# A change to a kernel

A Trainium2 kernel in raw Bass. Each change is traced through the code before it is run; then its result is given, and at the end why.

## The inputs

From the reference program:

~~~python
D_MODEL = 1024
BATCH = 1
SEQ = 512
DEPTH = 2
DEC_BATCH = 8
DEC_SEQ = 4
PAST_LEN = 4096
PAGE_SIZE = 128
D_FF = 2816
ML_HEADS = 4
ML_DK = 128
ML_DV = D_MODEL // ML_HEADS
GLA_HEADS = 4
GLA_DK = 128
GLA_DV = D_MODEL // GLA_HEADS
GLA_RANK = 16
GLA_TAU = 16.0
LRU_WIDTH = D_MODEL
LRU_BLOCKS = 8
LRU_BW = LRU_WIDTH // LRU_BLOCKS
LRU_C = 8.0
CONV_W = 4
CHUNK = 64
N_BRANCH = 3
EPS = 1e-6
ML_QK = ML_HEADS * ML_DK
GLA_QK = GLA_HEADS * GLA_DK
SPLITS = (ML_QK, ML_QK, D_MODEL, D_MODEL, 2 * ML_HEADS, GLA_QK, GLA_QK, D_MODEL, D_MODEL, GLA_RANK, LRU_WIDTH, LRU_WIDTH, N_BRANCH * D_MODEL)
D_IN = ML_QK * 2 + D_MODEL * 2 + 2 * ML_HEADS + GLA_QK * 2 + D_MODEL * 2 + GLA_RANK + LRU_WIDTH * 2 + N_BRANCH * D_MODEL
kernel_name = 'hybrid_mlstm_gla_rglru_macaron_step'
F32 = jnp.float32
~~~

The reference program's inputs, by name, type and shape:

~~~text
x_prompt: float32 [1, 512, 1024]
x_sample: float32 [8, 4, 1024]
state_mlstm_C: float32 [2, 8, 4, 256, 128]
state_mlstm_n: float32 [2, 8, 4, 128]
state_mlstm_m: float32 [2, 8, 4]
state_gla_S: float32 [2, 8, 4, 128, 256]
state_lru_h: float32 [2, 8, 1024]
state_lru_conv: float32 [2, 8, 3, 1024]
norm_ffn1: float32 [2, 1024]
w_ffn1_in: float32 [2, 1024, 5632]
w_ffn1_out: float32 [2, 2816, 1024]
norm_mix: float32 [2, 1024]
w_in: float32 [2, 1024, 11288]
b_ml_if: float32 [2, 8]
g_ml_norm: float32 [2, 1024]
w_gla_lr2: float32 [2, 16, 512]
b_gla_gate: float32 [2, 512]
g_gla_norm: float32 [2, 1024]
w_conv: float32 [2, 4, 1024]
b_conv: float32 [2, 1024]
w_lru_a: float32 [2, 8, 128, 128]
b_lru_a: float32 [2, 1024]
w_lru_i: float32 [2, 8, 128, 128]
b_lru_i: float32 [2, 1024]
lru_lambda: float32 [2, 1024]
w_out: float32 [2, 1024, 1024]
norm_ffn2: float32 [2, 1024]
w_ffn2_in: float32 [2, 1024, 5632]
w_ffn2_out: float32 [2, 2816, 1024]
norm_final: float32 [1024]
~~~

## The kernel

This version passes the check below. Parts that the changes do not touch are left out, as marked.

~~~python
from contextlib import ExitStack
import concourse.bass as bass
from concourse import mybir
F32 = mybir.dt.float32
F32R = mybir.dt.float32r
I32 = mybir.dt.int32
ALU = mybir.AluOpType
ACT = mybir.ActivationFunctionType
ds = bass.ds
P = 128
D = 1024
KT = D // P
DEPTH = 2
T = 512
SEQS, TS = 8, 4
# ... lines 16 to 19 left out
HEADS = 4
DK = 128
DV = D // HEADS
# ... lines 23 to 26 left out
LEVELS = [64, 32, 16, 8, 4, 2, 1]
NL = len(LEVELS)
NLS = 2
FF_HALVES = [12, 10]
# ... lines 31 to 33 left out
FFN_TILES = 2 * sum(FF_HALVES) + 2 * KT
# ... lines 35 to 37 left out
GATE_TILES = 2
MIX_TILES = GATE_TILES + 2 * HEADS * HEAD_TILES + KT // 2 * LRU_TILES
OUT_BLOCKS, OUT_TILES = KT // 2, KT
# ... lines 41 to 44 left out
TILE_MIX = FFN_TILES
TILE_OUT = TILE_MIX + MIX_TILES
TILE_FFN2 = TILE_OUT + OUT_TILES
LAYER_TILES = TILE_FFN2 + FFN_TILES
V_MIX, V_FFN2, V_NEXT, V_GML, V_GGLA = 0, 8, 16, 24, 32
V_CONV, V_BCONV, V_BA, V_BI, V_LAM, V_BGLA = 40, 72, 80, 88, 96, 104
V_COLS = 108
V_FIRST = DEPTH * V_COLS
V_ALL = V_FIRST + KT
GATE_W = KT * P
# ... lines 55 to 61 left out
        self.eng, self.sem, self.ready, self.n = eng, sem, ready, 0
# ... lines 63 to 72 left out
    def link(self, ins):
        self.n += 1
        ins.then_inc(self.sem, 1)
        self.eng.wait_ge(self.sem, self.n)
CONST_LOADS = 9
def trunk(nc, x_T, w_up1, w_down1, w_mix, w_gates, w_o, w_up2, w_down2, vec, b_if, w_lr2, w_ra, w_ri, consts, level_masks,
          m0, c0, n0, s0, h0, conv0, o_y, o_pc, o_pm, o_ps, o_ph, o_pconv,
          o_sc, o_sn, o_sm, o_ss, o_sh, o_sconv, rows_dram):
    with ExitStack() as ctx:
        def sb(name, shape, dt=F32, where=ctx):
            return where.enter_context(nc.sbuf_tensor(name, shape, dt))
        def sem(name):
            return ctx.enter_context(nc.semaphore(name))
        x = sb("x", [P, KT, N])
        xh = sb("xh", [P, KT, N], F32R)
        xl = sb("xl", [P, KT, N], F32R)
# ... lines 89 to 92 left out
        V = sb("vectors", [P, V_ALL])
# ... lines 94 to 100 left out
        xg = sb("xg", [P, N])
# ... lines 102 to 107 left out
        masks = sb("masks", [P, NL, P], I32)
# ... lines 109 to 114 left out
        t8 = sb("t8", [P, SEQS])
# ... lines 116 to 119 left out
        gwh, gwl = (t[:, FF_HALVES[1]:FF_HALVES[0], :].rearrange("p t n -> p (t n)")[:, 0:GATE_W] for t in (hh, hl))
# ... lines 121 to 127 left out
        qT = sb("qT", [P, N], where=heads)
# ... lines 129 to 131 left out
        seven = sb("seven", [P, NL, N], where=heads)
# ... lines 133 to 151 left out
        lxs = sb("lxs", [P, 2, SEQS, TS + 3], where=lru)
        xc = sb("xc", [P, 2, N], where=lru)
        ii = sb("ii", [P, 2, N], where=lru)
        tt = sb("tt", [P, 2, N], where=lru)
# ... lines 156 to 160 left out
        cv0 = sb("cv0", [P, KT, SEQS, 3], where=lru)
# ... lines 162 to 165 left out
        lru.close()
        def psum(name, shape):
            return ctx.enter_context(nc.psum_tensor(name, shape, F32))
        pair = [psum("stream_a", [P, 2, 512]), psum("stream_b", [P, 2, 512])]
        Q = psum("mix", [P, 4, 512])
        const_loaded = sem("const_loaded")
        x_loaded = sem("x_loaded")
        vec_loaded = sem("vec_loaded")
        block_loaded = [sem("block_loaded_0"), sem("block_loaded_1")]
        split_done = sem("split_done")
        tile_done = sem("tile_done")
        tile_free = sem("tile_free")
# ... lines 178 to 183 stand in the diff
        c8_ready = sem("c8_ready")
        c8_in = sem("c8_in")
        gate_loaded = sem("gate_loaded")
# ... lines 187 to 210 left out
        l_vec, l_w = sem("l_vectors_loaded"), sem("l_weights_loaded")
# ... lines 212 to 214 left out
        m_ready = sem("m_ready")
# ... lines 216 to 219 left out
        glr = xg[64:80, :]
        kh, bc, eb = sq, acc, sd
        rr, aa = sd, (sq, xg)
        def halves(ap):
            return ap.rearrange("p (a b) -> p a b", a=2)
        def banks(p):
            return p[:, :, 0:HALF]
        block = ctx.enter_context(nc.Block())
        @block.sync
        def _(sp):
            sp.dma_start(V[:], vec).then_inc(vec_loaded, 16)
# ... lines 231 to 234 left out
            def ffn(L, first, w_up, w_down, gates=False):
                n = L * LAYER_BLOCKS + first
                up = down = 0
                for half, tiles in enumerate(FF_HALVES):
                    if gates and half == 1:
                        sp.dma_start(gstage[:], w_gates[L]).then_inc(gate_loaded, 16)
                    with sp.Fori(0, tiles // 2) as i:
                        for j in range(2):
                            load(i * 2 + (n + j), j, w_up[L, i * 2 + (up + j)])
                    n = n + tiles
                    up += tiles
                    with sp.Fori(0, KT // 2) as i:
                        for j in range(2):
                            load(i * 2 + (n + j), j, w_down[L, i * 2 + (down + j), :, 0:tiles * P])
                    n = n + KT
                    down += KT
            sp.wait_ge(init_done, 1)
            with sp.Fori(0, DEPTH) as L:
                ffn(L, 0, w_up1, w_down1, gates=True)
# ... lines 254 to 259 left out
                ffn(L, BLK_FFN2, w_up2, w_down2)
# ... lines 261 to 266 left out
        def _(pool):
# ... lines 268 to 273 left out
            def split(half_n, through, slot, width):
# ... lines 275 to 279 left out
                pool.tensor_tensor(wl[:, slot, 0:width], stage[:, slot, 0:width],
                                   wh[:, slot, 0:width].bitcast(F32), ALU.subtract).then_inc(split_done, 1)
            def run(L, first, blocks, width, first_tile, tiles_each, ahead, before=None):
                half = L * (LAYER_BLOCKS // 2) + first // 2
                t = L * LAYER_TILES + first_tile
                last = t if before is None else L * LAYER_TILES + before
# ... lines 286 to 292 left out
            def gate_weights(L, free):
                pool.wait_ge(gate_loaded, L * 16 + 16)
                pool.wait_ge(tile_done, L * LAYER_TILES + (free + 2))
                chain.restart()
                chain.link(pool.tensor_tensor(gwh, gstage[:], spread(zero_t[:], 1, GATE_W), ALU.add))
                pool.tensor_tensor(gwl, gstage[:], gwh.bitcast(F32), ALU.subtract).then_inc(gate_split, 1)
            def ffn(L, first, first_tile, ahead, gates=False):
                for half, tiles in enumerate(FF_HALVES):
                    run(L, first, tiles, 2 * D, first_tile, 2, ahead)
                    if gates and half == 1:
                        gate_weights(L, first_tile)
                    run(L, first + tiles, KT, tiles * P, first_tile + 2 * tiles, 1, 2)
                    ahead = 1
                    first += tiles + KT
                    first_tile += 2 * tiles + KT
            pool.wait_ge(init_done, 1)
            with pool.Fori(0, DEPTH) as L:
                ffn(L, 0, 0, 1, gates=True)
                run(L, BLK_MIX, MIX_BLOCKS, 2 * D, TILE_MIX + GATE_TILES, 2, 1, before=FFN_TILES)
                run(L, BLK_OUT, OUT_BLOCKS, 2 * D, TILE_OUT, 2, 2)
                ffn(L, BLK_FFN2, TILE_FFN2, 2)
            chain.end()
        @block.tensor
        def _(pe):
            def three_pass(out, lhs, rhs, first, last):
                (lh, ll), (rh, rl) = lhs, rhs
                for a, b, f, z in ((lh, rh, first, False), (ll, rh, False, False), (lh, rl, False, last)):
# ... lines 320 to 322 left out
                pe.wait_ge(split_done, n + 3)
            def tile(t, slot, k_tiles, width, col, act=(xh, xl), weights=(wh, wl), late=None, fresh=None,
                     count=1):
# ... lines 326 to 333 stand in the diff
                    mm = three_pass(lambda h: p[:, h, 0:HALF],
                                    [lambda h, w=w: w[:, c0_:c0_ + P] for w in weights],
                                    [lambda h, a=a: a[:, k, h * HALF:(h + 1) * HALF] for a in act],
                                    k == 0, k == k_tiles - 1)
                mm.then_inc(tile_done, count)
# ... lines 339 to 343 left out
            def ffn_in_block(L, n, t, j, norm=None):
                block_ready(n)
                tile(t, 0, KT, 2 * P, 0, weights=(wh[:, j], wl[:, j]), fresh=norm)
                if norm is not None:
                    pe.wait_ge(acc_ready, norm)
                    norm_squares().then_inc(norm_sum, 1)
                tile(t + 1, 1, KT, 2 * P, P, weights=(wh[:, j], wl[:, j]))
            def ffn(L, first, first_tile, h_base, norm):
                n = L * LAYER_BLOCKS + first
                t = L * LAYER_TILES + first_tile
                hd = L * (2 * sum(FF_HALVES)) + h_base
                for half, tiles in enumerate(FF_HALVES):
                    start = 0
                    if half == 0:
                        for j in range(2):
                            ffn_in_block(L, n + j, t + 2 * j, j, norm if j == 0 else None)
                        start = 1
                    with pe.Fori(start, tiles // 2) as i:
                        for j in range(2):
                            ffn_in_block(L, i * 2 + (n + j), i * 4 + (t + 2 * j), j)
                    n, t, hd = n + tiles, t + 2 * tiles, hd + tiles
# ... lines 365 to 373 stand in the diff
                    pe.wait_ge(tile_free, t + which + 1)
                    for c, tok in enumerate(starts):
                        out = pair[which][:, c // 2, c % 2 * DV:(c % 2 + 1) * DV]
                        for k in range(KT):
                            for a, b, f, z in ((xh, wh, k == 0, False), (xl, wh, False, False),
                                               (xh, wl, False, k == KT - 1)):
# ... lines 380 to 382 left out
            def pair_block(n, t, j, after_first=None):
                block_ready(n)
                tile(t, 0, KT, 2 * P, 0, weights=(wh[:, j], wl[:, j]))
                if after_first:
                    after_first()
# ... lines 388 to 394 stand in the diff
                for c in range(NC + 1):
                    tok = c * C if c < NC else N - C
# ... lines 397 to 413 left out
            def mlstm_head(L, i):
                B = L * HEADS + i
                n = L * LAYER_BLOCKS + i * HEAD_BLOCKS + BLK_MIX
                t = L * LAYER_TILES + i * HEAD_TILES + (TILE_MIX + GATE_TILES)
                taken = L * (8 * HEADS) + i * 4 + 1
# ... lines 419 to 425 stand in the diff
                for c in range(NC):
                    sl = slice(c * C, (c + 1) * C)
                    pe.matmul(Q[:, 0, sl], kT[:, sl], qT[:, sl], start=True, stop=True)
                for c in range(NC):
                    sl = slice(c * C, (c + 1) * C)
                    pe.transpose(Q[:, 1, sl], kT[:, sl], ident[:])
                sm = slice(T, N)
                pe.matmul(Q[0:NS, 2, 0:NS], kT[:, sm], qT[:, sm], start=True, stop=True)
# ... lines 434 to 444 left out
                def over_chunks(v):
                    vs = slice(v * P, (v + 1) * P)
                    for c in range(NC):
                        sl = slice(c * C, (c + 1) * C)
# ... lines 449 to 476 left out
            def gla_head(L, i):
                B = L * HEADS + i
                n = L * LAYER_BLOCKS + i * HEAD_BLOCKS + (BLK_MIX + HEADS * HEAD_BLOCKS)
                t = L * LAYER_TILES + i * HEAD_TILES + (TILE_MIX + GATE_TILES + HEADS * HEAD_TILES)
                pe.wait_ge(b_lr, B * 16 + 16)
                pe.wait_ge(root_done, L * (2 * HEADS) + HEADS + 1 + i)
                for h in range(2):
                    mm = pe.matmul(Q[:, h, 0:HALF], lr2[64:80, :], xg[64:80, h * HALF:(h + 1) * HALF],
# ... lines 485 to 489 left out
                sm = slice(T, N)
# ... lines 491 to 494 left out
                def scores():
                    pe.wait_ge(b_fac, B + 1)
                    for r in range(NL + 1):
                        q = ring(r)
                        for c in range(NC):
                            sl = slice(c * C, (c + 1) * C)
                            lhs, rhs = (kT[:, sl], qT[:, sl]) if r == 0 else (seven[:, r - 1, sl], seven[:, r - 1, sl])
                            mm = pe.matmul(Q[:, q, sl], lhs, rhs, start=True, stop=True)
                        mm.then_inc(b_ring, 1)
                    q = ring(NL + 1)
                    for c in range(NC):
                        sl = slice(c * C, (c + 1) * C)
                        mm = pe.transpose(Q[:, q, sl], kh[:, sl], ident[:])
                    mm.then_inc(b_ring, 1)
                    q = ring(NL + 2)
                    pe.transpose(Q[0:NS, q, P:2 * P], kh[:, sm], ident[:])
                    pe.matmul(Q[0:NS, q, 0:NS], kT[:, sm], qT[:, sm], start=True, stop=True)
                    for e in range(NLS):
                        lv = seven[:, NL - NLS + e, sm]
# ... lines 514 to 519 left out
                def outputs():
# ... lines 521 to 526 left out
                    for v in range(2):
                        vs = slice(v * P, (v + 1) * P)
                        for c in range(NC):
                            sl = slice(c * C, (c + 1) * C)
# ... lines 531 to 544 left out
            def lru_pair(L, i, j2):
                pr = L * (KT // 2) + i * 2 + j2
                n = L * LAYER_BLOCKS + i * 6 + (BLK_MIX + 2 * HEADS * HEAD_BLOCKS + 3 * j2)
                t = L * LAYER_TILES + i * 12 + (TILE_MIX + GATE_TILES + 2 * HEADS * HEAD_TILES + 6 * j2)
# ... lines 549 to 563 left out
            with pe.Fori(0, DEPTH) as L:
                ffn(L, 0, 0, 0, L * (3 * KT) + KT)
# ... lines 566 to 572 left out
                    lru_pair(L, i, 1)
                with pe.Fori(0, OUT_BLOCKS // 2) as i:
                    for j in range(2):
# ... lines 576 to 585 stand in the diff
        @block.scalar
# ... lines 587 to 593 stand in the diff
                act.dma_start(dst[:], consts[0:dst.shape[0], col:col + width]).then_inc(const_loaded, 16)
                col += width
            act.dma_start(masks[:], level_masks).then_inc(const_loaded, 16)
            act.dma_start(bif[:], b_if).then_inc(const_loaded, 16)
            act.dma_start(m0t[:], m0).then_inc(const_loaded, 16)
            def ln_1p_exp_neg_abs(dst, src, done):
# ... lines 600 to 607 stand in the diff
            act.wait_ge(const_loaded, 16 * CONST_LOADS)
            for l in range(DEPTH):
                ln_1p_exp_neg_abs(c8[:, l * KT:(l + 1) * KT],
                                  V[:, l * V_COLS + V_LAM:l * V_COLS + V_LAM + KT], c8_in)
            def norm_root(k, tokens_too=False):
                act.wait_ge(norm_sum, k + 1)
                if tokens_too:
                    act.activation(sdT[:], Q[:, 2, 0:NC + 1], ACT.Sqrt, bias=eps_t[:], scale=1.0 / D)
                act.activation(halves(sd[:]), banks(Q[:, 0:2]), ACT.Sqrt, bias=eps_t[:],
# ... lines 617 to 626 stand in the diff
                    with act.Fori(0, tiles // 2) as i:
                        for j in range(2):
                            tile_taken(i * 4 + (t + 2 * j))
                            act.activation(sg[:], gs[:], ACT.Silu).then_inc(silu_done, 1)
                    t = t + 2 * tiles
# ... lines 632 to 638 stand in the diff
                    tile_taken(t + v)
                    act.activation(Gm[:, v, :], tg[:], ACT.Sigmoid).then_inc(gate_act, 1)
                for v in range(2):
# ... lines 642 to 644 left out
            def head_root():
                act.activation(halves(hsq[:, 1, :]), banks(Q[:, 0:2]), ACT.Sqrt, bias=eps_t[:],
                               scale=1.0 / DV).then_inc(root_done, 1)
            def mlstm_head(L, i):
                B = L * HEADS + i
                t = L * LAYER_TILES + i * HEAD_TILES + (TILE_MIX + GATE_TILES)
                stored = L * (16 * STORES) + i * 48 + 32
                act.dma_start(RB.rearrange("p a b -> p (a b)"),
                              spread(rows_dram[ds(i, 1), :], 0, P)).then_inc(a_rows, 16)
# ... lines 654 to 660 left out
                for c in range(NC):
                    sl = slice(c * C, (c + 1) * C)
# ... lines 663 to 677 left out
            def gla_head(L, i, last=False):
                B = L * HEADS + i
                t = L * LAYER_TILES + i * HEAD_TILES + (TILE_MIX + GATE_TILES + HEADS * HEAD_TILES)
# ... lines 681 to 690 left out
                act.activation(seven[:, 0:NL - NLS, 0:T], seven[:, 0:NL - NLS, 0:T], ACT.Exp, scale=inv)
                act.activation(seven[:, NL - NLS:NL, :], seven[:, NL - NLS:NL, :], ACT.Exp, scale=inv)
                act.activation(eb[:], bc[:], ACT.Exp, scale=inv)
                act.activation(kh[:], kh[:], ACT.Exp, scale=inv).then_inc(b_exp, 1)
# ... lines 695 to 706 left out
            def lru_pair(L, i, j2):
                pr = L * (KT // 2) + i * 2 + j2
                t = L * LAYER_TILES + i * 12 + (TILE_MIX + GATE_TILES + 2 * HEADS * HEAD_TILES + 6 * j2)
                def gates(j):
                    k = pr * 2 + j
                    g = L * V_COLS + i * 4 + (2 * j2 + j)
                    act.wait_ge(l_ri, k + 1)
                    act.activation(halves(rr[:]), banks(Q[:, 0:2]), ACT.Sigmoid, bias=V[:, ds(g + V_BA, 1)])
                    act.activation(halves(ii[:, j]), banks(Q[:, 2:4]), ACT.Sigmoid,
                                   bias=V[:, ds(g + V_BI, 1)]).then_inc(l_sig, 1)
                    act.wait_ge(l_sig, k + 2)
                    c = L * KT + i * 4 + (2 * j2 + j)
                    act.activation(aa[j][:], rr[:], ACT.Exp, scale=c8[:, ds(c, 1)])
                    act.activation(tt[:, j], rr[:], ACT.Tanh, scale=nc8[:, ds(c, 1)]).then_inc(l_at, 1)
                    act.wait_ge(l_min, k + 1)
                    act.activation(tt[:, j], tt[:, j], ACT.Sqrt).then_inc(l_mult, 1)
# ... lines 723 to 727 left out
                gates(1)
                gelu(1)
                for v in range(2):
# ... lines 731 to 737 stand in the diff
                ln_1p_exp_neg_abs(merged[0:HEADS, 6, :], merged[0:HEADS, 5, :], gate_ln)
                act.wait_ge(rows_ready, L + 1)
                act.dma_start(rows_dram, merged[0:HEADS, 0:4, :].rearrange("h a b -> h (a b)")).then_inc(rows_stored, 16)
# ... lines 741 to 751 left out
                act.dma_start(h0t[:], h0[L]).then_inc(l_vec, 16)
                act.dma_start(cv0[:], conv0[L]).then_inc(l_vec, 16)
# ... lines 754 to 757 left out
                    lru_pair(L, i, 1)
                act.wait_ge(lru_done, L * (KT // 2) + KT // 2 + 1)
                for dst, src in ((o_ph[L], ph), (o_sh[L], sh), (o_pconv[L], pcv), (o_sconv[L], scv)):
# ... lines 761 to 768 stand in the diff
        def _(dve):
            chain = Chain(dve, dve_chain, init_done)
            link = chain.link
            tt_, ts_, stt = dve.tensor_tensor, dve.tensor_scalar, dve.scalar_tensor_tensor
            rs2 = halves(rstd[:])
            def tile_ready(t):
                dve.wait_ge(tile_done, t + 3)
            def take(t, slot, dst, scale=None):
                tile_ready(t)
                if scale is None:
                    ins = tt_(halves(dst), banks(pair[slot]), rs2, ALU.mult)
                else:
                    ins = stt(halves(dst), banks(pair[slot]), scale, rs2, ALU.mult, ALU.mult)
# ... lines 782 to 790 stand in the diff
            def residual(t, slot, m, scale):
                tile_ready(t)
                stt(halves(x[:, m, :]), banks(pair[slot]), scale, halves(x[:, m, :]),
                    ALU.mult, ALU.add).then_inc(tile_free, 1)
                dve.wait_ge(tile_free, t + 3)
# ... lines 796 to 802 left out
            def ffn(L, first_tile, h_base, norm, g_col):
                t = L * LAYER_TILES + first_tile
                hd = L * (2 * sum(FF_HALVES)) + h_base
                reciprocal_norm(norm)
                for half, tiles in enumerate(FF_HALVES):
                    with dve.Fori(0, tiles // 2) as i:
                        chain.restart()
                        for j in range(2):
                            tj = i * 4 + (t + 2 * j)
                            take(tj, 0, gs[:])
                            take(tj + 1, 1, us[:])
                            dve.wait_ge(silu_done, hd + i * 2 + (j + 1))
                            link(tt_(hp[:], sg[:], us[:], ALU.mult))
                            hi = hh[:, i * 2 + j, :]
                            link(dve.tensor_copy(hi, hp[:]))
                            tt_(hl[:, i * 2 + j, :], hp[:], hi.bitcast(F32), ALU.subtract).then_inc(h_done, 1)
                            dve.wait_ge(h_done, hd + i * 2 + (j + 1))
                    t, hd = t + 2 * tiles, hd + tiles
                    if half == 1:
                        clear_acc()
                    with dve.Fori(0, KT // 2) as i:
                        chain.restart()
                        for j in range(2):
                            residual(i * 2 + (t + j), j, i * 2 + j, 0.5)
                            if half == 1:
                                prepare(i * 2 + j, g_col + i * 2 + j, norm * KT + i * 2 + (KT + j))
                    t = t + KT
            dve.memset(t8[:], 0.0).then_inc(tile_free, 2)
            dve.wait_ge(tile_free, 2)
            dve.memset(t8[:], 0.0).then_inc(root_done, 1)
            dve.wait_ge(root_done, 1)
            dve.memset(t8[:], 0.0).then_inc(head_samples, 1)
            dve.wait_ge(head_samples, 1)
            dve.memset(t8[:], 0.0).then_inc(l_sig, 1)
            dve.wait_ge(l_sig, 1)
            dve.memset(t8[:], 0.0).then_inc(lru_done, 1)
# ... lines 839 to 845 stand in the diff
            for l in range(DEPTH):
                s_ = slice(l * KT, (l + 1) * KT)
                lam = V[:, l * V_COLS + V_LAM:l * V_COLS + V_LAM + KT]
                link(ts_(t8[:, 0:KT], lam, -1.0, 0.0, ALU.mult, ALU.max))
                link(tt_(t8[:, 0:KT], t8[:, 0:KT], c8[:, s_], ALU.add))
                link(ts_(c8[:, s_], t8[:, 0:KT], -8.0, None, ALU.mult))
                link(ts_(nc8[:, s_], t8[:, 0:KT], 8.0, None, ALU.mult))
# ... lines 853 to 862 stand in the diff
                link(stt(R[7], R[5], 0.0, R[6], ALU.min, ALU.subtract))
                link(dve.tensor_tensor_scan(R[5], reset[0:HEADS, :], R[7], 0.0, ALU.mult, ALU.add))
                link(tt_(R[3], R[4], R[5], ALU.subtract))
                m0_ = m0t[:, ds(L, 1), :].rearrange("p a s -> p (a s)")
                link(tt_(t8[0:HEADS, :], R[7][:, T:N:TS], m0_, ALU.add))
# ... lines 868 to 870 left out
                link(tt_(R[0][:, T:N:TS], R[4][:, T:N:TS], t8[0:HEADS, :], ALU.max))
                link(dve.tensor_tensor_scan(R[7], R[6], R[0], 0.0, ALU.add, ALU.max))
                link(ts_(R[2], R[7], -1.0, None, ALU.mult))
                link(tt_(R[0], R[5], R[7], ALU.subtract))
                link(dve.tensor_copy(R[1][:, 0:C], R[0][:, 0:C]))
                for c in range(1, NC):
                    link(ts_(R[1][:, c * C:(c + 1) * C], R[0][:, c * C:(c + 1) * C], R[7][:, c * C - 1:c * C],
# ... lines 878 to 885 left out
            def take_prompt_values(t):
                tile_ready(t)
                tt_(val[:, 0:NC, 0:DV], pair[0][:].rearrange("p a (b v) -> p (a b) v", b=2),
                    spread(rstdT[:, 0:NC].unsqueeze(2), 2, DV), ALU.mult).then_inc(tile_free, 1)
                dve.wait_ge(tile_free, t + 3)
            def take_sample_values(t):
                tile_ready(t)
                ts_(val[0:NS, NC, 0:DV], pair[1][C - NS:C, 0, 0:DV], rstdT[C - NS:C, NC:NC + 1], None,
                    ALU.mult).then_inc(tile_free, 1)
                dve.wait_ge(tile_free, t + 3)
            def take_gate(L, i, t, slot, v, acts, kind, g_col, between=None):
                take(t, slot, tg[:])
# ... lines 898 to 902 left out
                if kind == "branch":
                    link(stt(Gm[:, v, :], Gm[:, v, :], V[:, ds(g_col, 1)], tg[:], ALU.mult, ALU.mult))
            def states(c_, width, dec, b_of, up, done, base):
# ... lines 906 to 909 left out
                else:
                    ins = stt(Cst[:, c_, 0:width], Cst[:, c_ - 1, 0:width], dec(c_), src, ALU.mult, ALU.add)
                ins.then_inc(done, 1)
                dve.wait_ge(done, base + (c_ + 1))
            def sample_states(decay, pair_, b_, updated, B, number):
                dve.wait_ge(updated, B * 4 + (pair_ + 1))
                for e in range(2):
                    s_ = 2 * pair_ + e
                    k = T + s_ * TS + TS - 1
                    ins = stt(CS[:, s_, :], CS[:, s_, :], decay[:, k:k + 1], Q[:, b_, e * DV:(e + 1) * DV],
                              ALU.mult, ALU.add)
                ins.then_inc(head_samples, 1)
                dve.wait_ge(head_samples, number * 4 + (pair_ + 2))
# ... lines 923 to 926 left out
            def merge_head(i, first, number, done=None):
                dve.wait_ge(root_done, number + 2)
                link(dve.reciprocal(hsq[:, 1, :], hsq[:, 1, :]))
                r = spread(hsq[:, 1, :].unsqueeze(1), 1, 2)
                mo_ = merged[:, ds(i * 2, 2), :]
                if first:
                    link(tt_(mo_, Hh[:], r, ALU.mult))
                else:
                    link(tt_(Hh[:], Hh[:], r, ALU.mult))
                    ins = tt_(mo_, mo_, Hh[:], ALU.add)
                    if done is None:
                        link(ins)
                    else:
                        ins.then_inc(done, 1)
            def mlstm_head(L, i, first=False):
                B = L * HEADS + i
                number = L * (2 * HEADS) + i
                t = L * LAYER_TILES + i * HEAD_TILES + (TILE_MIX + GATE_TILES)
                acts = L * (8 * HEADS) + i * 4
                gcol = L * V_COLS + i * 2 + V_GML
                chain.restart()
                take(t, 0, qT[:])
                take(t + 1, 1, kT[:], DK ** -0.5)
                dve.wait_ge(a_si, B + 1)
                link(tt_(qs[:], qT[:], SI, ALU.mult))
# ... lines 952 to 963 left out
                link(tt_(Kw[:], Q[:, 1, :].rearrange("p (c t) -> p c t", c=NC),
                         spread(exv[:, :, C - 1:C], 2, P), ALU.mult))
# ... lines 966 to 979 stand in the diff
                    link(stt(tg[:, sl], den, -1.0, EM[:, sl], ALU.mult, ALU.max))
                    link(tt_(tg[:, sl], tg[:, sl], den, ALU.max))
# ... lines 982 to 991 left out
                for v in range(2):
                    ins = stt(halves(Hh[:, v, :]), banks(Q[:, 0:2]), -1.0 / DV, halves(Hh[:, v, :]), ALU.mult, ALU.add)
                ins.then_inc(a_hc, 1)
                sample_states(SI, 0, 2, a_us, B, number)
                sample_states(SI, 1, 3, a_us, B, number)
# ... lines 997 to 999 left out
                sample_states(SI, 2, 2, a_us, B, number)
                sample_states(SI, 3, 3, a_us, B, number)
            def gla_head(L, i, first=False):
                B = L * HEADS + i
                number = L * (2 * HEADS) + i + HEADS
                t = L * LAYER_TILES + i * HEAD_TILES + (TILE_MIX + GATE_TILES + HEADS * HEAD_TILES)
                acts = L * (8 * HEADS) + i * 4 + 4 * HEADS
                gcol = L * V_COLS + i * 2 + V_GGLA
                chain.restart()
                dve.wait_ge(b_z, B + 1)
# ... lines 1010 to 1021 stand in the diff
                    ev = seven[:, l, 0:m_].rearrange("p (n a h) -> p n a h", a=2, h=h_)
                    mid = spread(bv[:, :, 0, h_ - 1:h_], 2, h_)
                    tt_(ev[:, :, 1, :], bv[:, :, 1, :], mid, ALU.subtract)
                    ins = tt_(ev[:, :, 0, :], mid, bv[:, :, 0, :], ALU.subtract)
# ... lines 1026 to 1028 left out
                tt_(kh[:, 0:T].rearrange("p (c t) -> p c t", c=NC), spread(bp[:, :, C - 1:C], 2, C), bp, ALU.subtract)
                tt_(kh[:, T:N].rearrange("p (c t) -> p c t", c=SEQS), spread(bs[:, :, TS - 1:TS], 2, TS), bs,
                    ALU.subtract).then_inc(b_diff, 1)
                take(t + 1, 1, kT[:])
                dve.wait_ge(b_exp, B + 1)
                for l in range(NL):
                    if l == NL // 2:
                        take_prompt_values(t + 2)
                    h_ = LEVELS[l]
                    m_ = N if l >= NL - NLS else T
                    ev = seven[:, l, 0:m_].rearrange("p (n a h) -> p n a h", a=2, h=h_)
                    for a, src in ((1, qT), (0, kT)):
                        sv = src[:, 0:m_].rearrange("p (n a h) -> p n a h", a=2, h=h_)
                        tt_(ev[:, :, a, :], ev[:, :, a, :], sv[:, :, a, :], ALU.mult)
                tt_(qs[:], qT[:], eb[:], ALU.mult)
                link(tt_(kh[:], kh[:], kT[:], ALU.mult))
                take_sample_values(t + 3)
                dve.memset(t8[:], 0.0).then_inc(b_fac, 1)
# ... lines 1047 to 1060 left out
                for r in range(NL + 1):
# ... lines 1062 to 1067 left out
                for e in range(NLS):
                    link(dve.copy_predicated(As, masks[0:NS, NL - NLS + e, 0:NS], Q[0:NS, 1, (e + 1) * NS:(e + 2) * NS]))
# ... lines 1070 to 1074 left out
                merge_head(HEADS - 1 if first else i - 1, first, number - 1)
# ... lines 1076 to 1079 left out
                sample_states(eb, 0, 3, b_us, B, number)
                square_sum(b_sq, B, b_sqs)
                take_gate(L, i, t + 7, 1, 1, acts + 3, "branch", gcol + 1,
                          between=lambda: (sample_states(eb, 1, 2, b_us, B, number),
                                           sample_states(eb, 2, 3, b_us, B, number)))
                sample_states(eb, 3, 2, b_us, B, number)
                link(tt_(Hh[:], Hh[:], Gm[:], ALU.mult))
            def lru_pair(L, i, j2):
                pr = L * (KT // 2) + i * 2 + j2
                t = L * LAYER_TILES + i * 12 + (TILE_MIX + GATE_TILES + 2 * HEADS * HEAD_TILES + 6 * j2)
                chain.restart()
                def at(j):
                    return i * 4 + (2 * j2 + j)
                def take_x(j):
# ... lines 1094 to 1104 stand in the diff
                    w = [V[:, ds(col + (V_CONV + KT * a), 1)] for a in range(4)]
                    b = V[:, ds(col + V_BCONV, 1)]
                    ts_(xc[:, j, 0:T], lxp[:, j, 0:T], w[0], b, ALU.mult, ALU.add)
                    link(ts_(xs, lxs[:, j, :, 0:TS], w[0], b, ALU.mult, ALU.add))
                    for a in range(1, 4):
                        stt(xc[:, j, 0:T], lxp[:, j, a:a + T], w[a], xc[:, j, 0:T], ALU.mult, ALU.add)
                        ins = stt(xs, lxs[:, j, :, a:a + TS], w[a], xs, ALU.mult, ALU.add)
# ... lines 1112 to 1114 left out
                    dve.tensor_copy(pcv[:, at(j), :], lxp[:, j, T:T + 3])
                    dve.tensor_copy(scv[:, at(j), :, :], lxs[:, j, :, TS:TS + 3])
                def recur(j):
# ... lines 1118 to 1120 left out
                    stt(tt[:, j], hseq[:, j, :], 1.0, tt[:, j], ALU.add, ALU.mult).then_inc(l_min, 1)
                    link(tt_(ii[:, j], ii[:, j], xc[:, j, :], ALU.mult))
                    dve.wait_ge(l_mult, k + 1)
                    link(dve.memset(tt[:, j, 0:1], 1.0))
                    link(tt_(ii[:, j], ii[:, j], tt[:, j], ALU.mult))
                    starts = slice(T, N, TS)
                    link(tt_(t8[:], aa[j][:, starts], h0t[:, at(j), :], ALU.mult))
                    link(tt_(ii[:, j, starts], ii[:, j, starts], t8[:], ALU.add))
                    link(dve.memset(aa[j][:, starts], 0.0))
                    link(dve.tensor_tensor_scan(hseq[:, j, :], aa[j][:], ii[:, j], 0.0, ALU.mult, ALU.add))
                    dve.tensor_copy(ph[:, ds(at(j), 1)], hseq[:, j, T - 1:T])
                    link(dve.tensor_copy(sh[:, at(j), :], hseq[:, j, T + TS - 1:N:TS]))
                def take_y(v):
                    take(t + 2 + v, v, lyg[:, v, :])
                take_x(0)
                conv(0)
                take_x(1)
                conv(1)
# ... lines 1139 to 1147 stand in the diff
                    link(tt_(tt[:, v], tt[:, v], merged[:, at(v), :], ALU.add))
                    link(dve.tensor_copy(mh[:, at(v), :], tt[:, v]))
                    tt_(ml[:, at(v), :], tt[:, v], mh[:, at(v), :].bitcast(F32), ALU.subtract).then_inc(m_ready, 1)
                    dve.wait_ge(m_ready, pr * 2 + (v + 1))
                dve.memset(t8[:], 0.0).then_inc(lru_done, 1)
# ... lines 1153 to 1158 stand in the diff
                dve.wait_ge(rows_ready, L + 1)
                chain.restart()
                link(dve.memset(val[:, :, DV:DV + P], 1.0))
                mlstm_head(L, 0, first=True)
# ... lines 1163 to 1165 left out
                gla_head(L, 0, first=True)
                chain.hold()
                with dve.Fori(1, HEADS) as i:
                    gla_head(L, i)
# ... lines 1170 to 1176 stand in the diff
                    lru_pair(L, i, 1)
                clear_acc()
                with dve.Fori(0, KT // 2) as i:
                    chain.restart()
                    for j in range(2):
                        residual(L * LAYER_TILES + i * 2 + (TILE_OUT + j), j, i * 2 + j, 1.0)
                        prepare(i * 2 + j, L * V_COLS + i * 2 + (V_FFN2 + j), L * (3 * KT) + i * 2 + (2 * KT + j))
                dve.wait_ge(state_stored, L * (16 * STORES) + 16 * STORES)
                ffn(L, TILE_FFN2, sum(FF_HALVES), L * 3 + 2, L * V_COLS + V_NEXT)
            reciprocal_norm(3 * DEPTH)
            chain.end()
            for m in range(KT):
                g = (DEPTH - 1) * V_COLS + V_NEXT + m
                stt(x[:, m, :], x[:, m, :], V[:, g:g + 1], rstd[:], ALU.mult, ALU.mult).then_inc(y_ready, 1)
def _layout(inputs):
# ... lines 1192 to 1196 left out
    out["x_T"] = xs.T.reshape(KT, P, N).transpose(1, 0, 2)
# ... lines 1198 to 1200 left out
    def down(w):
        w = w.reshape(DEPTH, FF // P, P, KT, P).transpose(0, 3, 2, 1, 4)
        b = np.zeros((DEPTH, 2 * KT, P, FF_HALVES[0] * P), f)
        first = 0
        for h, n in enumerate(FF_HALVES):
            b[:, h * KT:(h + 1) * KT, :, 0:n * P] = w[:, :, :, first:first + n].reshape(DEPTH, KT, P, n * P)
            first += n
# ... lines 1208 to 1213 left out
    qk, g8, r16 = HEADS * DK, 2 * HEADS, a["w_gla_lr2"].shape[1]
# ... lines 1215 to 1217 left out
    for q, k, v, o, br in ((mq, mk, mv, mo, 0), (gq, gk, gv, gg, 1)):
        for h in range(HEADS):
            c1, c2 = slice(h * DK, (h + 1) * DK), slice(h * DV, (h + 1) * DV)
            order += [q[..., c1], k[..., c1], v[..., c2], o[..., c2], mg[..., br * D + h * DV:br * D + (h + 1) * DV]]
    for j in range(KT // 2):
        c2 = slice(j * 2 * P, (j + 1) * 2 * P)
# ... lines 1224 to 1238 left out
    out["w_lr2"] = a["w_gla_lr2"].reshape(DEPTH, r16, HEADS, DK).transpose(0, 2, 1, 3)
# ... lines 1240 to 1295 left out
~~~

## The check

Each version is built for the chip and then run in the instruction-level simulator with its race detector on. The run must end, and the outputs must be finite and agree with the reference within bounds. A version can fail by a data race, a semaphore race, a deadlock, NaN or inf, wrong values, a read of memory that it has not written, or a refusal by the build. The simulator fills memory that was never written with NaN and refuses most reads of bytes that still belong to an earlier tile.

## Change 1, to the kernel above

~~~diff
--- before.py
+++ after.py
@@ -178,6 +178,7 @@
         silu_done = sem("silu_done")
         h_done = sem("h_done")
         sq_ready = sem("sq_ready")
+        xh_ready = sem("xh_ready")
         acc_ready = sem("acc_ready")
         norm_sum = sem("norm_sum")
         sd_ready = sem("sd_ready")
@@ -326,8 +327,8 @@
                 p = pair[slot]
                 pe.wait_ge(tile_free, t + 1)
                 for k in range(k_tiles):
-                    if late and k == k_tiles - 1:
-                        late()
+                    if late and k >= k_tiles - 2:
+                        late(k_tiles - 1 - k)
                     if fresh is not None:
                         pe.wait_ge(acc_ready, fresh - (k_tiles - 1 - k))
                     c0_ = k * width + col
@@ -365,9 +366,8 @@
                     with pe.Fori(0, KT // 2) as i:
                         for j in range(2):
                             block_ready(i * 2 + (n + j))
-                            pe.wait_ge(h_done, hd - 1)
                             tile(i * 2 + (t + j), j, tiles, P, 0, act=(hh, hl), weights=(wh[:, j], wl[:, j]),
-                                 late=lambda: pe.wait_ge(h_done, hd))
+                                 late=lambda left: pe.wait_ge(h_done, hd - left))
                     n, t = n + KT, t + KT
             def value_tiles(t, j):
                 for which, starts in enumerate(([c * C for c in range(NC)], [N - C])):
@@ -388,7 +388,7 @@
                 tile(t + 1, 1, KT, 2 * P, P, weights=(wh[:, j], wl[:, j]))
             def gate_block(L):
                 pe.wait_ge(gate_split, L + 1)
-                tile(L * LAYER_TILES + TILE_MIX, 0, KT, P, 0, weights=(gwh, gwl), count=GATE_TILES,
+                tile(L * LAYER_TILES + (TILE_MIX + 1), 1, KT, P, 0, weights=(gwh, gwl), count=GATE_TILES,
                      fresh=L * (3 * KT) + 2 * KT)
                 pe.wait_ge(acc_ready, L * (3 * KT) + 2 * KT)
                 norm_squares()
@@ -419,7 +419,7 @@
                 pair_block(n, t, 0)
                 block_ready(n + 1)
                 value_tiles(t + 2, 1)
-                pe.wait_ge(tile_free, t + 6)
+                pe.wait_ge(tile_free, t + 4)
                 pe.wait_ge(a_rows, B * 16 + 16)
                 pe.wait_ge(root_done, L * (2 * HEADS) + i + 1)
                 pe.wait_ge(head_samples, taken)
@@ -576,10 +576,9 @@
                         n = L * LAYER_BLOCKS + i * 2 + (BLK_OUT + j)
                         t = L * LAYER_TILES + i * 4 + (TILE_OUT + 2 * j)
                         block_ready(n)
-                        pe.wait_ge(m_ready, L * KT + (KT - 1))
                         for e in range(2):
                             tile(t + e, e, KT, 2 * P, e * P, act=(mh, ml), weights=(wh[:, j], wl[:, j]),
-                                 late=lambda: pe.wait_ge(m_ready, L * KT + KT))
+                                 late=lambda left: pe.wait_ge(m_ready, L * KT + (KT - left)))
                 ffn(L, BLK_FFN2, TILE_FFN2, sum(FF_HALVES), L * (3 * KT) + 3 * KT)
             pe.wait_ge(acc_ready, DEPTH * 3 * KT + KT)
             norm_squares().then_inc(norm_sum, 1)
@@ -587,7 +586,9 @@
         def _(act):
             chain = Chain(act, act_chain, init_done)
             act.wait_ge(init_done, 1)
-            act.dma_start(x[:], x_T).then_inc(x_loaded, 16)
+            act.wait_ge(vec_loaded, 16)
+            for k in range(0, KT, KT // 2):
+                act.dma_start(x[:, k:k + KT // 2, :], x_T[:, k:k + KT // 2, :]).then_inc(x_loaded, 16)
             col = 0
             for dst in (ident, ones, neg_p, neg_s, seqm, reset):
                 width = dst.shape[1]
@@ -600,8 +601,12 @@
                 chain.link(act.activation(dst, src, ACT.Abs))
                 chain.link(act.activation(dst, dst, ACT.Exp, scale=-1.0))
                 act.activation(dst, dst, ACT.Ln, bias=one_t[0:dst.shape[0], :]).then_inc(done, 1)
-            act.wait_ge(x_loaded, 16)
+            def high_part(m, g_col):
+                act.activation(xh[:, m, :], x[:, m, :], ACT.Copy, scale=V[:, ds(g_col, 1)]).then_inc(xh_ready, 1)
+            act.wait_ge(vec_loaded, 16)
             for m in range(KT):
+                act.wait_ge(x_loaded, 16 * (m // (KT // 2)) + 16)
+                high_part(m, V_FIRST + m)
                 if m:
                     act.wait_ge(acc_ready, m)
                 act.activation(sq[:], x[:, m, :], ACT.Square).then_inc(sq_ready, 1)
@@ -617,10 +622,11 @@
                                scale=1.0 / D).then_inc(sd_ready, 1)
             def tile_taken(t):
                 act.wait_ge(tile_free, t + 3)
-            def squares(t, m):
+            def squares(t, m, g_col):
                 tile_taken(t)
+                high_part(m, g_col)
                 act.activation(sq[:], x[:, m, :], ACT.Square).then_inc(sq_ready, 1)
-            def ffn(L, first_tile, norm):
+            def ffn(L, first_tile, norm, g_col):
                 t = L * LAYER_TILES + first_tile
                 norm_root(norm)
                 for half, tiles in enumerate(FF_HALVES):
@@ -632,7 +638,7 @@
                     if half == 1:
                         with act.Fori(0, KT // 2) as i:
                             for j in range(2):
-                                squares(i * 2 + (t + j), i * 2 + j)
+                                squares(i * 2 + (t + j), i * 2 + j, g_col + i * 2 + j)
                     t = t + KT
             def gate_tiles(t):
                 for v in range(2):
@@ -731,7 +737,7 @@
                     tile_taken(t + 4 + v)
                     act.activation(tt[:, v], tt[:, v], ACT.Sigmoid).then_inc(l_act, 1)
             with act.Fori(0, DEPTH) as L:
-                ffn(L, 0, L * 3)
+                ffn(L, 0, L * 3, L * V_COLS + V_MIX)
                 norm_root(L * 3 + 1, tokens_too=True)
                 chain.restart()
                 act.wait_ge(gate_in, L + 1)
@@ -761,8 +767,9 @@
                     act.dma_start(dst, src[:]).then_inc(state_stored, 16)
                 with act.Fori(0, KT // 2) as i:
                     for j in range(2):
-                        squares(L * LAYER_TILES + i * 2 + (TILE_OUT + j), i * 2 + j)
-                ffn(L, TILE_FFN2, L * 3 + 2)
+                        squares(L * LAYER_TILES + i * 2 + (TILE_OUT + j), i * 2 + j,
+                                L * V_COLS + i * 2 + (V_FFN2 + j))
+                ffn(L, TILE_FFN2, L * 3 + 2, L * V_COLS + V_NEXT)
             chain.end()
             norm_root(3 * DEPTH)
         @block.vector
@@ -782,9 +789,8 @@
                 ins.then_inc(tile_free, 1)
                 dve.wait_ge(tile_free, t + 3)
             def prepare(m, g_col, n_sq):
-                link(ts_(xg[:], x[:, m, :], V[:, ds(g_col, 1)], None, ALU.mult))
-                link(dve.tensor_copy(xh[:, m, :], xg[:]))
-                tt_(xl[:, m, :], xg[:], xh[:, m, :].bitcast(F32), ALU.subtract)
+                dve.wait_ge(xh_ready, n_sq + 1)
+                stt(xl[:, m, :], x[:, m, :], V[:, ds(g_col, 1)], xh[:, m, :].bitcast(F32), ALU.mult, ALU.subtract)
                 dve.wait_ge(sq_ready, n_sq + 1)
                 tt_(acc[:], acc[:], sq[:], ALU.add).then_inc(acc_ready, 1)
                 dve.wait_ge(acc_ready, n_sq + 1)
@@ -839,7 +845,6 @@
             dve.wait_ge(lru_done, 1)
             clear_acc()
             dve.wait_ge(vec_loaded, 16)
-            dve.wait_ge(x_loaded, 16)
             for m in range(KT):
                 prepare(m, V_FIRST + m, m)
             dve.wait_ge(c8_in, DEPTH)
@@ -853,10 +858,10 @@
             def gate_rows(L):
                 R = [merged[0:HEADS, r, :] for r in range(KT)]
                 tile_ready(L * LAYER_TILES + (TILE_MIX + 1))
-                g = banks(pair[0])
+                g = banks(pair[1])
                 link(tt_(halves(R[4]), g[0:HEADS], rs2[0:HEADS], ALU.mult))
                 link(tt_(halves(R[5]), g[32:32 + HEADS], rs2[32:32 + HEADS], ALU.mult))
-                tt_(halves(glr), g[64:80], rs2[64:80], ALU.mult).then_inc(tile_free, GATE_TILES)
+                tt_(halves(glr), g[64:80], rs2[64:80], ALU.mult).then_inc(tile_free, 1)
                 link(ts_(R[4], R[4], bif[:, ds(L, 1), 0], None, ALU.add))
                 ts_(R[5], R[5], bif[:, ds(L, 1), 1], None, ALU.add).then_inc(gate_in, 1)
                 dve.wait_ge(gate_ln, L + 1)
@@ -966,14 +971,14 @@
                 link(dve.tensor_copy(Kts[:], Q[0:NS, 2, NS:NS + P]))
                 tt_(Kws[:], spread(Kts[:].unsqueeze(1), 1, SEQS),
                     spread(Ex[0:NS, T + TS - 1:N:TS].unsqueeze(2), 2, P), ALU.mult).then_inc(a_kw, 1)
-                if not first:
-                    merge_head(i - 1, True, number - 1)
                 dve.wait_ge(a_cs, B * 32 + 32)
                 link(tt_(qn[:].rearrange("p (s t) -> p s t", t=TS), qs[:, T:N].rearrange("p (s t) -> p s t", t=TS),
                          spread(nS[:, 0, :].unsqueeze(2), 2, TS), ALU.mult))
                 take_gate(L, i, t + 4, 0, 0, acts, "sigmoid", None)
                 for c in range(NC):
                     states(c, DV + P, lambda c: SI[:, c * C + C - 1:(c + 1) * C], lambda c: c, a_u, a_c, B * NC)
+                if not first:
+                    merge_head(i - 1, True, number - 1)
                 take_gate(L, i, t + 5, 1, 1, acts + 1, "sigmoid", None)
                 dve.wait_ge(a_den, B + 1)
                 for sl, den in ((slice(0, T), Q[:, 2, :]), (slice(T, N), Q[:, 3, 2 * NS:3 * NS])):
@@ -1010,12 +1015,11 @@
                 z, l_, la = seven[:, 0, :], seven[:, 1, :], seven[:, 2, :]
                 ts_(halves(z), banks(Q[:, 0:2]), V[:, ds(L * V_COLS + i + V_BGLA, 1)], None,
                     ALU.add).then_inc(b_zin, 1)
+                take(t, 0, qT[:], DK ** -0.5)
                 dve.wait_ge(b_ln, B + 1)
                 link(stt(la, z, 0.0, l_, ALU.min, ALU.subtract))
                 link(dve.tensor_tensor_scan(bc[:], reset[:], la, 0.0, ALU.mult, ALU.add))
                 for l in range(NL):
-                    if l == NL // 2:
-                        take(t, 0, qT[:], DK ** -0.5)
                     h_ = LEVELS[l]
                     m_ = N if l >= NL - NLS else T
                     bv = bc[:, 0:m_].rearrange("p (n a h) -> p n a h", a=2, h=h_)
@@ -1094,11 +1098,12 @@
                     tile_ready(t + j)
                     tt_(lxp[:, j, 3:3 + HALF], pair[j][:, 0, 0:HALF], rstd[:, 0:HALF], ALU.mult)
                     tt_(lxp[:, j, 3 + HALF:3 + T], pair[j][:, 1, 0:T - HALF], rstd[:, HALF:T], ALU.mult)
-                    dve.tensor_copy(lxs[:, j, :, 0:3], cv0[:, at(j), :, :])
                     tt_(lxs[:, j, :, 3:3 + TS],
                         pair[j][:, 1, T - HALF:HALF].rearrange("p (s t) -> p s t", t=TS),
                         rstd[:, T:N].rearrange("p (s t) -> p s t", t=TS), ALU.mult).then_inc(tile_free, 1)
                     dve.wait_ge(tile_free, t + (j + 3))
+                    dve.wait_ge(l_vec, L * 32 + 32)
+                    dve.tensor_copy(lxs[:, j, :, 0:3], cv0[:, at(j), :, :])
                 def conv(j):
                     col = L * V_COLS + i * 4 + (2 * j2 + j)
                     xs = xc[:, j, T:N].rearrange("p (s t) -> p s t", t=TS)
@@ -1139,9 +1144,11 @@
                 take_y(0)
                 recur(0)
                 take_y(1)
+                take(t + 4, 0, tt[:, 0])
                 recur(1)
                 for v in range(2):
-                    take(t + 4 + v, v, tt[:, v])
+                    if v:
+                        take(t + 5, 1, tt[:, 1])
                     dve.wait_ge(l_act, pr * 4 + (3 + v))
                     link(tt_(tt[:, v], tt[:, v], lyg[:, v, :], ALU.mult))
                     link(tt_(tt[:, v], tt[:, v], hseq[:, v, :], ALU.mult))
@@ -1153,6 +1160,8 @@
                 dve.wait_ge(lru_done, pr + 2)
             with dve.Fori(0, DEPTH) as L:
                 ffn(L, 0, 0, L * 3, L * V_COLS + V_MIX)
+                dve.memset(t8[:], 0.0).then_inc(tile_free, 1)
+                dve.wait_ge(tile_free, L * LAYER_TILES + (TILE_MIX + 3))
                 reciprocal_norm(L * 3 + 1)
                 link(dve.reciprocal(rstdT[:], sdT[:]))
                 gate_rows(L)
@@ -1170,7 +1179,6 @@
                 chain.restart()
                 merge_head(HEADS - 1, False, L * (2 * HEADS) + (2 * HEADS - 1), heads_done)
                 dve.wait_ge(heads_done, L + 1)
-                dve.wait_ge(l_vec, L * 32 + 32)
                 link(dve.memset(lxp[:, :, 0:3], 0.0))
                 with dve.Fori(0, KT // 4) as i:
                     lru_pair(L, i, 0)
~~~

### Trace

1. Inventory, in diff order.
- New semaphore `xh_ready`.
- `tile`: `late` is called at the last two k steps with the count left.
- FFN down: the up-front `h_done` wait moves into `late`.
- Gate tile: slot 0 to slot 1, tile `TILE_MIX + 1`.
- mLSTM PE wait `tile_free`: t+6 to t+4.
- OUT tiles: the `m_ready` wait moves into `late`.
- ACT loads `x` in two DMAs on `x_loaded`, after `vec_loaded`.
- ACT writes `xh` by `high_part`, and waits for 16 then 32 on `x_loaded`.
- `squares` and `ffn` on ACT gain `g_col`.
- `prepare` on DVE is one `stt` into `xl`; the DVE wait on `x_loaded` goes.
- `gate_rows` reads `pair[1]` and releases 1; a memset after ffn releases 1.
- mLSTM `merge_head` moves behind `states`; GLA `take(t, 0, qT)` moves up.
- `take_x`: the `cv0` copy and the `l_vec` wait move to the end.
- LRU `take(t + 4)` moves before `recur(1)`; the global `l_vec` wait goes.

2. FFN down: who covers k = 0 to tiles-3 now that the wait at hd-1 is gone? Down tile t waits `tile_free >= t + 1`, with base 2, so tiles through t-2 are released. Tile t-2 is the gate half of the last hidden index. DVE takes it after `dve.wait_ge(h_done, ...)` for the index before, so `h_done = hd-1` already held. With 12 tiles, k=10 waits hd-1 and k=11 waits hd. The `tile_free` wait orders the rest.

3. Gate tile: do the counts meet? After FFN1, `tile_free` is 2+TILE_MIX per layer base. PE waits (TILE_MIX+1)+1 = TILE_MIX+2, which frees both slots. The memset makes it TILE_MIX+3, exactly the DVE wait. `gate_rows` makes TILE_MIX+4. Head tile TILE_MIX+2 in slot 0 needs TILE_MIX+3; the next, in slot 1, needs TILE_MIX+4, which comes after the read of `pair[1]`. `tile_done` rises by 2, so `tile_ready(TILE_MIX + 1)`, at TILE_MIX+4, is met.

4. mLSTM wait t+4: `take(t)` and `take(t+1)` bring `tile_free` to t+4, so `qT` and `kT` are written before the score matmuls. The waits before the matmuls that read `val` are in lines left out; nothing is concluded on them.

5. OUT tiles: `mh` indices 0 to 5 have no `m_ready` wait of their own. The first OUT tile, slot 0, needs the last pair's tile t+4 released. That take now sits before `recur(1)`, but still in the last pair's body, after the pair before ended with `dve.wait_ge(m_ready, pr * 2 + (v + 1))`, that is L*8+6. k=6 waits 7 and k=7 waits 8. The earlier take did not break it.

6. `x_loaded`: two transfers are started back to back on the ACT queue, `x[:, 0:4, :]` then `x[:, 4:8, :]`, each `.then_inc(x_loaded, 16)`, with no wait between them. For m = 0 to 3 ACT runs `act.wait_ge(x_loaded, 16)`; for m = 4 to 7 it waits for 32. Can 16 be reached without the first half landed? The Trainium skill's DMA page states that a DMA's 16 comes from engines finishing independently, that completion is not FIFO per issuing engine, and that with two DMAs in flight on one semaphore an intermediate wait can pass on the second's increments. The wait for 32 is the total and is sound.

7. Does another line close the wait at 16? Only `vec_loaded` stands before the DMAs, and it covers `V`. The constants use `const_loaded` with only a total wait, `16 * CONST_LOADS`. DVE no longer waits on `x_loaded`; it follows `xh_ready`, which inherits the weak wait. So `high_part(0, ...)` can read `x[:, 0, :]` on the strength of the other half's increments. A wait that different increments can meet stands at the first trip.

8. `prepare`: `stt` computes x*g - xh into `xl`. The counts run 0 to 7, then 8 onward for the FFN1 output, L*24+16+m after OUT and L*24+24+m after FFN2. ACT makes one `xh_ready` increment per call in that order. Is `xh` overwritten while PE reads it? `tile_taken(t)` follows DVE's `tile_ready(t)` on a down or OUT tile, and matmuls complete in program order, so earlier reads of `xh` are done. Copy with a [P,1] scale is an ordinary ACTIVATE operand.

9. mLSTM `merge_head`: it reads `Hh` and `hsq` of the head before. The printed lines write `Hh` again only after it, and `root_done` for that head was already required by PE. `take_gate` writes `tg`, which the merge does not read. No new wait cycle shows.

10. GLA `take(t, 0, qT)`: DVE has waited `b_z` for this head, and PE completes matmuls in order, so the previous head's reads of `qT` are done. `qT` is not among the `z`, `l_`, `la` slices.

11. `take_x`: before, the copy `lxs[:, j, :, 0:3]` stood ahead of the `tt_` whose `tile_free` increment DVE waited for, which covered it. Now it is the last line, after both waits, with no increment. `conv(j)` issues `ts_(xc ...)` and then `link(ts_(xs, lxs[:, j, :, 0:TS], ...))`, which reads columns 0 to 3, three of them from that copy. The skill's VectorE page says the DRAIN does not make same-engine read-after-write safe. It also reports that one intervening DVE op removed the stale read when measured, but that is timing and not a semaphore. The link's own wait comes after the read. This is an unordered access pair, met first in layer 0's first LRU pair.

12. LRU `take(t + 4, 0, tt[:, 0])`: `recur(0)` last reads `tt[:, 0]` in a linked op. PE needs only t+2 released in the printed rule, and `take_y(0)` does that. The lines of PE between are left out.

13. Weighing: two faults stand. The `x_loaded` wait at 16 is met in the first moments of the run; the unlinked `lxs` copy is a data race met much later. The forecast is a semaphore race on `x_loaded`. If the detector took same-queue DMAs as ordered, the data race on `lxs` would be the next to show.

Verdict before the run: it fails with a semaphore race (chance of passing: 8 in 100).

### Result

The version failed with a semaphore race.

~~~text
SemaphoreRace: Activation (I-5560) waits for semaphore $101 x_loaded >= 16, which can be met by Activation (I-5547) (incremented it to 16) and also by Activation (I-5548) (incremented it to 32): on hardware the wait may pass after either.
~~~

## Trying a fix

Steps 6 and 7 found this: Activation I-5547 and I-5548 are the two `x` loads, and `x_loaded >= 16` can be met by either. Each half needs its own semaphore. The same patch orders the `lxs` copy of step 11, which needs a wait before `conv(j)`.

~~~diff
--- before.py
+++ after.py
@@ -171,4 +171,5 @@
         const_loaded = sem("const_loaded")
         x_loaded = sem("x_loaded")
+        x_halves = [x_loaded, sem("x_rest_loaded")]
         vec_loaded = sem("vec_loaded")
         block_loaded = [sem("block_loaded_0"), sem("block_loaded_1")]
@@ -589,5 +590,5 @@
             act.wait_ge(vec_loaded, 16)
             for k in range(0, KT, KT // 2):
-                act.dma_start(x[:, k:k + KT // 2, :], x_T[:, k:k + KT // 2, :]).then_inc(x_loaded, 16)
+                act.dma_start(x[:, k:k + KT // 2, :], x_T[:, k:k + KT // 2, :]).then_inc(x_halves[k // (KT // 2)], 16)
             col = 0
             for dst in (ident, ones, neg_p, neg_s, seqm, reset):
@@ -606,5 +607,5 @@
             act.wait_ge(vec_loaded, 16)
             for m in range(KT):
-                act.wait_ge(x_loaded, 16 * (m // (KT // 2)) + 16)
+                act.wait_ge(x_halves[m // (KT // 2)], 16)
                 high_part(m, V_FIRST + m)
                 if m:
@@ -1104,5 +1105,5 @@
                     dve.wait_ge(tile_free, t + (j + 3))
                     dve.wait_ge(l_vec, L * 32 + 32)
-                    dve.tensor_copy(lxs[:, j, :, 0:3], cv0[:, at(j), :, :])
+                    link(dve.tensor_copy(lxs[:, j, :, 0:3], cv0[:, at(j), :, :]))
                 def conv(j):
                     col = L * V_COLS + i * 4 + (2 * j2 + j)
~~~

Each half now has one transfer and one total, 16, so no other increment can meet its wait, and `xh_ready` hands that order to DVE. The linked copy is complete before `conv(j)` reads it. One semaphore is added. The main risk is the dropped early `l_vec` wait: the `lxp` memset may have leaned on it for memory the heads used, through lines left out. A pass is more likely than not. Chance of passing: 75 in 100.

The patched version passed the check.

The pass confirms that the two halves with a semaphore each satisfy the check, and that the dropped early `l_vec` wait, a risk the forecast rested on left-out lines, does no harm there. The patched version was not run on a chip. The patch cures the fault and keeps both transfers; it gives up only the unwaited `lxs` copy, now followed by a DVE wait. No run tested that `link` alone, so its need is not proven.

## Why change 1 failed

A wait for part of a count is sound if every increment that it did not count is ordered after the wait, or after the increments that it counted. Here the second load's increment is ordered after neither: the message names both loads as able to meet the wait at 16, and the Trainium skill's DMA page gives the ground, that completion is not FIFO per issuing engine. Before the change one transfer filled `x`, so 16 was the full total, and DVE waited for it too.

A chip can be harmed: that page reports stale partitions read on trn2 with a shared semaphore. Here `high_part` and the `ACT.Square` could read `x` early. Wrong values on a chip: not run.

The trace in hindsight. The forecast was right. Step 6 decided it, by asking whether 16 can be reached without the first half, and step 7 found no other line that closes the wait. Step 7 is wrong that only `vec_loaded` stands before the DMAs: `act.wait_ge(init_done, 1)` stands there too, but it does not order the two loads against each other. Steps 4 and 12 rested partly on left-out lines and said so.

The unlinked `lxs` copy of step 11 is not confirmed by any run: the message stops earlier, and the patched version has the copy inside `link(...)`, so it was never tested unlinked with the first fault gone. Step 13's doubt, whether the detector takes DMAs of one queue as ordered, is settled for the increments of these two loads: it does not.

To carry over. When one load is split into several DMAs that are in flight together, check that every wait below the full total has a semaphore of its own, because a partial count on a shared one does not say which transfer landed.
